# A change to a kernel

A Trainium2 kernel in raw Bass. Each change is traced through the code before it is run; then its result is given, and at the end why.

## The inputs

From the reference program:

~~~python
D_MODEL = 1024
BATCH = 1
SEQ = 128
DEPTH = 1
DEC_BATCH = 1
DEC_SEQ = 1024
PAST_LEN = 128
GRID_W = 64
D_MIX = D_MODEL
N_HEADS_A = 4
HEAD_DIM_A = 64
V_DIM_A = 2 * HEAD_DIM_A
D_ATTN = N_HEADS_A * V_DIM_A
D_RG = D_MIX - D_ATTN
RG_BLOCKS = 8
RG_BLOCK_W = D_RG // RG_BLOCKS
RG_C = 8.0
CONV_W = 4
CONV_PAD_LEFT = 2
D_FF = 2816
N_MOD = 9
D_IN = 3 * D_ATTN + 2 * D_RG
ROPE_BASE = 10000.0
QBLOCK = 128
EPS = 1e-6
kernel_name = 'hymba_diffattn_rglru_macaron_dit_step'
_drawn_inputs = setup_inputs
def setup_inputs(seed: int = 0) -> dict:
    key = jax.random.key(seed)
    ks = jax.random.split(key, 32)
    f32 = jnp.float32
    nrm = lambda kk, shape, s: jax.random.normal(kk, shape, f32) * s
    a0 = jax.random.uniform(ks[24], (DEPTH, 2, D_RG), f32, 0.9, 0.999)
    return {
        'x_prompt': nrm(ks[0], (BATCH, SEQ, D_MODEL), 1.0),
        'x_sample': nrm(ks[1], (DEC_BATCH, DEC_SEQ, D_MODEL), 1.0),
        'cache_attn_k': nrm(ks[2], (DEC_BATCH, DEPTH, PAST_LEN, N_HEADS_A, 2 * HEAD_DIM_A), 1.0),
        'cache_attn_v': nrm(ks[3], (DEC_BATCH, DEPTH, PAST_LEN, N_HEADS_A, V_DIM_A), 1.0),
        'state_rglru': nrm(ks[4], (DEC_BATCH, DEPTH, 2, D_RG), 0.5),
        'c': nrm(ks[5], (DEC_BATCH, D_MODEL), 1.0),
        'c_ctx': nrm(ks[6], (D_MODEL,), 1.0),
        'norm_g': 1.0 + nrm(ks[7], (DEPTH, 3, D_MODEL), 0.01),
        'w_mod': nrm(ks[8], (DEPTH, D_MODEL, N_MOD * D_MODEL), D_MODEL ** -0.5),
        'b_mod': nrm(ks[9], (DEPTH, N_MOD * D_MODEL), 0.01),
        'ffn_w_gate': nrm(ks[10], (DEPTH, 2, D_MODEL, D_FF), D_MODEL ** -0.5),
        'ffn_w_up': nrm(ks[11], (DEPTH, 2, D_MODEL, D_FF), D_MODEL ** -0.5),
        'ffn_w_down': nrm(ks[12], (DEPTH, 2, D_FF, D_MODEL), D_FF ** -0.5),
        'w_in': nrm(ks[13], (DEPTH, D_MODEL, D_IN), D_MODEL ** -0.5),
        'w_out': nrm(ks[14], (DEPTH, D_MIX, D_MODEL), D_MIX ** -0.5),
        'diff_lambda': nrm(ks[15], (DEPTH, 4, HEAD_DIM_A), 0.1),
        'subln_g': 1.0 + nrm(ks[16], (DEPTH, V_DIM_A), 0.01),
        'conv_w': nrm(ks[17], (DEPTH, CONV_W, D_RG), CONV_W ** -0.5),
        'conv_b': nrm(ks[18], (DEPTH, D_RG), 0.01),
        'rg_w_r': nrm(ks[19], (DEPTH, 2, RG_BLOCKS, RG_BLOCK_W, RG_BLOCK_W), RG_BLOCK_W ** -0.5),
        'rg_b_r': nrm(ks[20], (DEPTH, 2, D_RG), 0.01),
        'rg_w_i': nrm(ks[21], (DEPTH, 2, RG_BLOCKS, RG_BLOCK_W, RG_BLOCK_W), RG_BLOCK_W ** -0.5),
        'rg_b_i': nrm(ks[22], (DEPTH, 2, D_RG), 0.01),
        'rg_lambda': jnp.log(a0) - jnp.log1p(-a0),
        'final_g': 1.0 + nrm(ks[23], (D_MODEL,), 0.01),
    }
def setup_inputs(seed=0):
    import zlib
    import numpy as np
    out = dict(_drawn_inputs(seed))
    spreads = {}
    factors = {'cache_attn_k': 36.832,
     'cache_attn_v': 32.208,
     'state_rglru': 13.732,
     'norm_g': 5.923,
     'b_mod': 2.69,
     'subln_g': 200.0,
     'conv_b': 13.313,
     'rg_b_r': 48.387,
     'rg_b_i': 35.796,
     'final_g': 197.181}
    for name, (base, spread) in spreads.items():
        noise = np.random.default_rng([zlib.crc32(name.encode()), seed]).standard_normal(out[name].shape)
        drawn = base * np.exp(spread * noise) if base else spread * noise
        out[name] = __import__('jax').numpy.asarray(drawn.astype(out[name].dtype))
    for name, factor in factors.items():
        out[name] = (out[name] * factor).astype(out[name].dtype)
    return out
~~~

## The kernel

This version passes the check below. Parts that the changes do not touch are left out, as marked.

~~~python
import math
from contextlib import ExitStack
import numpy as np
import concourse.bass as bass
from concourse import mybir
F32 = mybir.dt.float32
F32R = mybir.dt.float32r
ACT = mybir.ActivationFunctionType
ALU = mybir.AluOpType
AX = mybir.AxisListType
P = 128
D = 1024
KT = D // P
CTX = 128
LAT = 1024
T = CTX + LAT
CH = 384
NC = T // CH
FF = 2816
FT = FF // P
NG = FT // 2
NH = 4
DH = 64
RGT = 4
NB_MOD = 18
PRE = NB_MOD - NG
SLOTS = 5
EPS = 1e-6
KEY_TILES = [1] + [9] * 8
GROUP0 = [0] + [1 + 3 * t for t in range(9)]
GROUPS = GROUP0[9]
MIX_ORDER = (4, 5, 6, 7, 0, 1, 2, 3)
LAM_INIT = 0.8 - 0.6 * math.exp(0.0)
KEYS = T + 128
GRID_W = 64
XC = (0, 7)
def chunk(c):
    return slice(c * CH, (c + 1) * CH)
def conds(c):
    if c == 0:
        return [(0, 0, CTX), (1, CTX, CH)]
    return [(1, c * CH, (c + 1) * CH)]
def build(nc, a, out):
    ctx = ExitStack()
    with ctx:
        def sem(name):
            return ctx.enter_context(nc.semaphore(name))
        def sb(name, shape, dt=F32, stack=ctx):
            return stack.enter_context(nc.sbuf_tensor("sb_" + name, shape, dt))
# ... lines 50 to 65 left out
        tmp = sb("tmp", [P, 4, CH])
# ... lines 67 to 90 left out
        wiH = sb("wiH", [P, 2, 1024], F32R, mid)
        wiL = sb("wiL", [P, 2, 1024], F32R, mid)
# ... lines 93 to 97 left out
            cosT = sb("cosT", [P, LAT], F32, s)
            sinT = sb("sinT", [P, LAT], F32, s)
            swp = sb("swp", [P, LAT], F32, s)
# ... lines 101 to 107 left out
            rec = sb("rec", [P, 3, 2], F32, s)
# ... lines 109 to 123 left out
        xd = nc.dram_tensor("x_spilled", [KT, P, T], F32, kind="Internal").ap()
        ps = ctx.enter_context(nc.psum_tensor("ps", [P, 8, 512], F32))
# ... lines 126 to 157 left out
        m_ready = sem("m_ready")
        m_ev = sem("m_ev")
        v_ready = sem("v_ready")
        v_ev = sem("v_ev")
        xc_ready = sem("xc_ready")
        gate_ready = sem("gate_ready")
        gate_ev = sem("gate_ev")
        rg_a = sem("rg_a")
        rg_e = sem("rg_e")
        rg_m = sem("rg_m")
        rg_s = sem("rg_s")
        rg_y = sem("rg_y")
        gelu = sem("gelu")
        rg_out = sem("rg_out")
        acst = sem("acst")
        outs = sem("outs")
        lam_p = sem("lam_p")
        lam_e = sem("lam_e")
        roped = sem("roped")
        pp_hi = sem("pp_hi")
        pp_lo = sem("pp_lo")
        s_ready = sem("s_ready")
        mx_ready = sem("mx_ready")
        e_done = sem("e_done")
        pd_ready = sem("pd_ready")
        t_ready = sem("t_ready")
        t_hi = sem("t_hi")
        t_lo = sem("t_lo")
        o_ready = sem("o_ready")
        o_half = sem("o_half")
        o_done = sem("o_done")
        o_ss = sem("o_ss")
        o_sd = sem("o_sd")
        o_nrm = sem("o_nrm")
        ot_ready = sem("ot_ready")
        mix_hi = sem("mix_hi")
        mix_lo = sem("mix_lo")
        xback = sem("xback")
# ... lines 196 to 199 left out
        y_out = sem("y_out")
        gw = tmp[:].rearrange("p a b -> p (a b)")[:, 0:1024]
        SMALLS = ((cin[:], "c"), (bmod[:], "bmod"), (ng[:], "ng"), (fg[:], "fg"), (convw[:], "convw"),
                  (convb[:], "convb"), (gbias[:], "gbias"), (glam[:, 0], "glam"), (h0[:], "h0"),
                  (subg[:], "subg"), (sel[:], "sel"))
        N_SMALL = 16 * len(SMALLS)
        N_ACST = 16 * 6
        FIRST = {"g0": 3, "u0": 4}
# ... lines 208 to 211 left out
        used_in = [2 * NG, 2 * NG, 2 * NG, 2 * NG, 2 * NG]
        used_wo = [used_in[0] + 8, used_in[1] + 8, used_in[2] + 2, used_in[3] + 2, used_in[4]]
        used_f2 = [used_wo[0] + 4, used_wo[1] + 4, used_wo[2]]
        def nth(z, item, i):
            slot, j = (F1, F2)[z][item]
            base = used_f1[slot] if z == 0 else used_f2[slot] + (slot > 0)
            return slot, i * 2 + (base + j)
        def stats_bank(z, c):
            return 4 + c if z == 0 else 7
        def first(z, item):
            if z == 0:
                return FIRST[item], 0
            slot = {"g0": 1, "u0": 2}[item]
            return slot, used_f2[slot]
        blk = ctx.enter_context(nc.Block())
        def alone(eng):
            eng.sem_inc(passed[eng is nc.vector], 1)
        @blk.sync
        def _(sp):
            def load_raw(slot, n, src):
                sp.wait_ge(raw_used[slot], n + 1)
                sp.dma_start(raw[:, slot], src).then_inc(raw_full[slot], 16)
            def ffn_loads(z, i, last):
                if z == 0:
                    for q in range(4):
                        load_raw(*nth(z, f"m{q}", i), a["w_mod"][i + PRE, q])
                load_raw(*nth(z, "g1", i), a["w_gate"][i * 2 + (z * FT + 1)])
                load_raw(*nth(z, "u1", i), a["w_up"][i * 2 + (z * FT + 1)])
                load_raw(*nth(z, "d0", i), a["w_down"][i * 2 + z * FT])
                load_raw(*nth(z, "d1", i), a["w_down"][i * 2 + (z * FT + 1)])
                if not last:
                    load_raw(*nth(z, "g0", i), a["w_gate"][i * 2 + (z * FT + 2)])
                    load_raw(*nth(z, "u0", i), a["w_up"][i * 2 + (z * FT + 2)])
# ... lines 245 to 269 left out
            sp.wait_ge(rg_out, RGT)
            sp.dma_start(out["h"], hout[:]).then_inc(outs, 16)
            for dst, name in ((cosT, "cos"), (sinT, "sin"), (vc, "vc"), (ident, "ident")):
                sp.dma_start(dst[:], a[name]).then_inc(acst, 16)
            sp.dma_start(kc[:], a["kc"].rearrange("h p t -> p h t")).then_inc(acst, 16)
            sp.dma_start(dl[:].rearrange("p a b -> p (a b)"), a["dl"].partition_broadcast(P)).then_inc(acst, 16)
            with sp.Fori(0, 3) as i:
                for f in range(2):
                    load_raw(f, i + (used_in[f] + 5), a["w_in"][i * 2 + (10 + f)])
            sp.wait_ge(v_ev, 18)
            sp.dma_start(out["v"], v[:, 0]).then_inc(outs, 16)
            sp.wait_ge(m_ev, 6 + 16 * NC)
            sp.dma_start(out["k"].rearrange("h p t -> p h t"), x[:, 4:8, 0:CTX]).then_inc(outs, 16)
            load_raw(0, used_wo[0], a["w_out"][0])
            load_raw(1, used_wo[1], a["w_out"][1])
            sp.wait_ge(outs, 48)
            sp.wait_ge(spilled, 16 * KT)
            sp.wait_ge(pp_lo, (NH - 1) * 5 + 3)
            for k in range(KT):
                sp.dma_start(x[:, k], xd[k]).then_inc(xback, 16)
            with sp.Fori(0, 3) as i:
                for f in range(2):
                    load_raw(f, i + (used_wo[f] + 1), a["w_out"][i * 2 + (2 + f)])
            load_raw(*first(1, "g0"), a["w_gate"][FT])
            load_raw(*first(1, "u0"), a["w_up"][FT])
            with sp.Fori(0, NG - 1) as i:
                ffn_loads(1, i, False)
            ffn_loads(1, NG - 1, True)
            for c in range(NC):
                for k in range(KT):
                    sp.wait_ge(y_done, c * KT + k + 1)
                    sp.dma_start(out["y"][k, :, chunk(c)], x[:, k, chunk(c)]).then_inc(y_out, 16)
            sp.wait_ge(y_out, 16 * NC * KT)
        @blk.tensor
        def _(pe):
            for z in range(2):
                pe.sem_inc(ffn[z]["u"], 6)
                pe.sem_inc(ffn[z]["d"], 24)
            def three(o, wH, wL, xH, xL, begin, end):
                pe.matmul(o, wH, xH, start=begin, stop=False)
                pe.matmul(o, wH, xL, start=False, stop=False)
                return pe.matmul(o, wL, xH, start=False, stop=end)
            def stats(z, c, tiles=range(KT)):
                for k in tiles:
                    pe.wait_ge(nrm[z]["sq"], c * KT + k + 1)
                    if k == 0 and c > 0 and z > 0:
                        pe.wait_ge(nrm[z]["sd"], c)
                    pe.matmul(ps[:, stats_bank(z, c), 0:CH], ones[:], tmp[:, k % 2], start=k == 0,
                              stop=k == KT - 1).then_inc(nrm[z]["sq_used"], 1)
            def mod_partial(src, used):
                for kk in range(2):
                    for q in range(4):
                        m = pe.matmul(ps[32 * q:32 * q + 32, 7, :], cs[:, 2 * q + kk, :], src[:, q, kk * 512:(kk + 1) * 512],
                                      start=kk == 0, stop=kk == 1, tile_position=(0, 32 * q))
                        if kk == 1 and q == 3:
                            m.then_inc(mod_prod, 1)
                        elif kk == 1 and used:
                            m.then_inc(raw_used[q], 1)
            def mod_total():
                for n in range(4):
                    m = pe.matmul(ps[:, 7, 2 * n:2 * n + 2], modp[:, n * P:(n + 1) * P], sel[:], start=True, stop=True)
                m.then_inc(mod_sum, 1)
            def mod_block(b):
                if b < PRE:
                    pe.wait_ge(staged[b], 16)
                else:
                    mod_raw_full(b - PRE)
                if b:
                    pe.wait_ge(mod_done, b)
                mod_partial(stage[b] if b < PRE else raw, b >= PRE)
                pe.wait_ge(mod_copy, b + 1)
                mod_total()
            def mod_raw_full(i):
                for q in range(4):
                    slot, n = nth(0, f"m{q}", i)
                    pe.wait_ge(raw_full[slot], n * 16 + 16)
# ... lines 346 to 352 left out
            def ffn_pe(z, i, between=None):
# ... lines 354 to 360 left out
                for f in range(2):
                    for c in range(NC):
                        b = (f * NC + c) % 2
                        o = i * 6 + (f * NC + c)
                        if c == 0:
                            for w in "gu":
                                slot, n = nth(z, f"{w}{f}", i)
                                pe.wait_ge(raw_used[slot], n + 2 if f else n)
                        pe.wait_ge(s["silu"], o + 1)
                        if between is None or f:
# ... lines 371 to 381 left out
                        m.then_inc(s["u"], 1)
                        if with_mod and f == 0 and c == 0:
                            pe.wait_ge(mod_copy, i + (PRE + 1))
                            mod_total()
                        if between is not None and f == 0:
                            between(c)
                for w in ("d0", "d1"):
                    slot, n = nth(z, w, i)
                    pe.wait_ge(raw_used[slot], n + 2)
                for c in range(NC):
                    pe.wait_ge(s["hidlo"], i * 6 + (6 + c))
                    for t in range(KT):
# ... lines 394 to 398 left out
                        m.then_inc(s["d"], 1)
                        if last and c == 2:
                            stats(2 * z + 1, 1, (t,))
                    if last and c == 1:
                        if z == 0:
                            pe.wait_ge(mod_done, NB_MOD)
                        stats(2 * z + 1, 0)
            def first_mods(c):
                if c < 2:
                    mod_block(4 + 2 * c)
                    mod_block(5 + 2 * c)
            ffn_pe(0, 0, first_mods)
            with pe.Fori(1, NG - 1) as i:
                ffn_pe(0, i)
            ffn_pe(0, NG - 1)
            def in_chunk(e, c, o, slot_n):
                f = e % 2 if isinstance(e, int) else e[1]
                b = o % 6 if isinstance(o, int) else f * NC + c
                pe.wait_ge(raw_used[f], slot_n + 2)
                pe.wait_ge(m_ev, o + 1)
                for k in range(KT):
                    if e in (0, 2):
                        pe.wait_ge(nrm[1]["h"], c * KT + k + 1)
                    m = three(ps[:, b, 0:CH], wiH[:, f, k * P:(k + 1) * P], wiL[:, f, k * P:(k + 1) * P],
                              hH[:, k, chunk(c)], hL[:, k, chunk(c)], k == 0, k == KT - 1)
                m.then_inc(m_ready, 1)
            def gates(j):
                pe.wait_ge(xc_ready, j + 1)
                for n in range(12):
                    c, g = n % NC, n // NC
                    w = slice((j * 4 + g) * DH, (j * 4 + g + 1) * DH)
                    if j * 12 + n >= 2:
                        pe.wait_ge(gate_ev, j * 12 + n - 1)
                    for r in (slice(0, DH), slice(DH, P)):
                        m = pe.matmul(ps[r, 6 + n % 2, 0:CH], gw[r, w], x[r, XC[j % 2], chunk(c)], start=True, stop=True,
                                      tile_position=(r.start, r.start))
                    m.then_inc(gate_ready, 1)
            for c in range(NC):
                for f in range(2):
                    in_chunk(f, c, 2 * c + f, used_in[f])
# ... lines 439 to 449 left out
            for hf in range(2):
# ... lines 451 to 454 left out
                for t in range(T // P):
# ... lines 456 to 459 left out
                    for k in range(KT):
                        wv = slice((k % 4) * 256, (k % 4 + 1) * 256)
                        m = three(ps[:, n % 6, 0:256], hH[:, k, tk], hL[:, k, tk], wiH[:, k // 4, wv], wiL[:, k // 4, wv],
                                  k == 0, k == KT - 1)
                    m.then_inc(v_ready, 1)
# ... lines 465 to 469 left out
            def scores(q, m):
                k0, k1 = (0, CTX) if q == 0 else (CTX, KEYS)
                r = slice(m * DH, (m + 1) * DH)
                for c in range(-(-(k1 - k0) // CH)):
                    w = min(CH, k1 - k0 - c * CH)
                    kk = slice(k0 + c * CH, k0 + c * CH + w)
                    for j, (A, B) in enumerate(((qH, kH), (qH, kL), (qL, kH))):
                        mm = pe.matmul(ps[:, 3 * m + c, 0:w], A[r, q * P:(q + 1) * P], B[r, kk],
                                       start=j == 0, stop=j == 2, tile_position=(m * DH, 0))
                mm.then_inc(s_ready, 1)
            def group(hd, t, g):
                nk = KEY_TILES[t]
                if 3 * g >= nk:
                    return
                if g == 0:
                    pe.wait_ge(pd_ready, hd * 9 + (t + 1))
                pe.wait_ge(t_lo, hd * GROUPS + (GROUP0[t] + g + 1))
                for k in range(3 * g, min(3 * g + 3, nk)):
                    m = pe.transpose(ps[:, 6, (k % 3) * P:(k % 3 + 1) * P], pr[:, t % 2, 0, k * P:(k + 1) * P],
                                     ident[:])
                m.then_inc(t_ready, 1)
            def values(hd, t):
                nk = KEY_TILES[t]
                pe.wait_ge(t_lo, hd * GROUPS + (GROUP0[t + 1] + 1))
                pe.wait_ge(o_done, hd * 9 + (t + 2))
                for k in range(nk):
                    rhs = vHL[:, 0 if t == 0 else 1 + k].rearrange("p a b -> p (a b)")
                    pe.matmul(ps[:, 7, 0:256], pTH[:, t % 2, k], rhs, start=k == 0, stop=False)
                    m = pe.matmul(ps[:, 7, 0:256], pTL[:, t % 2, k], rhs, start=False, stop=k == nk - 1)
                m.then_inc(o_ready, 1)
            pe.wait_ge(m_ev, 6 + 48)
            pe.wait_ge(acst, N_ACST)
            with pe.Fori(0, NH) as hd:
                pe.wait_ge(pp_lo, hd * 5 + 3)
# ... lines 504 to 517 left out
            def out_chunk(i, c, between=None):
                for f in range(2):
                    pe.wait_ge(raw_used[f], i + (used_wo[f] + 2))
                    pe.wait_ge(w_x, i * 6 + (c * 2 + f + 1))
                    for n, k in enumerate(MIX_ORDER):
                        m = three(ps[:, f * NC + c, 0:CH], wiH[:, f, k * P:(k + 1) * P], wiL[:, f, k * P:(k + 1) * P],
                                  hH[:, k, chunk(c)], hL[:, k, chunk(c)], n == 0, n == KT - 1)
                        if n == KT - 1:
                            m.then_inc(w_ready, 1)
                        if between is not None:
                            between(f * KT + n)
            for c in range(NC):
                for hd in range(NH):
                    n = c * NH + hd
                    pe.wait_ge(o_nrm, n + 1)
                    if n >= 2:
                        pe.wait_ge(mix_lo, (n - 2) // NH * KT + RGT + (n - 2) % NH + 1)
                    for k in range(3):
                        m = pe.transpose(ps[:, 6 + n % 2, k * P:(k + 1) * P], v[:, c * 3 + k, hd * P:(hd + 1) * P],
# ... lines 537 to 555 left out
        def _(act):
# ... lines 557 to 559 left out
            act.sem_inc(o_ss, 1)
            def cast(dst, slot, n, free=None):
                act.wait_ge(raw_full[slot], n * 16 + 16)
                if free is not None:
                    act.wait_ge(*free)
                act.activation(dst, raw[:, slot], ACT.Copy).then_inc(w_hi, 1)
            def squares(z, c, ready, tiles=range(KT)):
                s = nrm[z]
                for k in tiles:
                    act.wait_ge(*ready(c, k))
                    n = c * KT + k
                    if n >= 2:
                        act.wait_ge(s["sq_used"], n - 1)
                    act.activation(tmp[:, k % 2], x[:, k, chunk(c)], ACT.Square).then_inc(s["sq"], 1)
            def root(z, c):
                s = nrm[z]
                act.wait_ge(s["sq_used"], (c + 1) * KT)
                if c > 0:
                    act.wait_ge(s["h"], c * KT)
                act.activation(rstd[:], ps[:, stats_bank(z, c), 0:CH], ACT.Sqrt, bias=eps[:, 0:1]).then_inc(s["sd"], 1)
            def h_hi(z, c, tiles=range(KT)):
                s = nrm[z]
                for k in tiles:
                    act.wait_ge(s["hf"], c * KT + k + 1)
                    for cond, b, e in conds(c):
                        m = act.activation(hH[:, k, b:e], tmp[:, 2 + k % 2, b - c * CH:e - c * CH], ACT.Identity,
                                           bias=mod[:, 3 * z * KT + k, cond:cond + 1])
                    m.then_inc(s["hi"], 1)
# ... lines 588 to 601 left out
            def mod_evac(b, used):
                act.wait_ge(mod_prod, b + 1)
                if used:
                    act.sem_inc(raw_used[3], 1)
                act.activation(modp[:], ps[:, 7, :], ACT.Copy).then_inc(mod_copy, 1)
# ... lines 607 to 625 left out
            for b in range(6, PRE + 1):
                mod_evac(b, b == PRE)
            def ffn_act(z, i, last, with_mod=True):
                s = ffn[z]
                def hidden(f, c):
                    o = i * 6 + (f * NC + c)
                    b = (f * NC + c) % 2
                    act.wait_ge(s["g"], o + 1)
                    act.wait_ge(s["prod"], o + 1)
                    act.activation(tmp[:, b], ps[:, b, 0:CH], ACT.Silu).then_inc(s["silu"], 1)
                    act.wait_ge(s["prod"], o + 3)
                    act.wait_ge(s["d"], i * 24 + 8 * (c + 1))
                    act.activation(hidH[:, f, chunk(c)], tmp[:, 2 + b], ACT.Copy).then_inc(s["hidhi"], 1)
                if z == 0 and with_mod:
                    mod_evac(i + PRE, True)
# ... lines 641 to 660 left out
            def in_evac(dst, o):
                act.wait_ge(m_ready, o + 1)
                act.activation(dst, ps[:, o % 6, 0:CH], ACT.Copy).then_inc(m_ev, 1)
# ... lines 664 to 672 left out
            def v_evac(n):
                act.wait_ge(v_ready, n + 1)
                act.activation(v[:, n % 9, n // 9 * 256:(n // 9 + 1) * 256], ps[:, n % 6, 0:256],
                               ACT.Copy).then_inc(v_ev, 1)
            act.wait_ge(spilled, 16 * KT)
            act.wait_ge(nrm[1]["h"], NC * KT)
            for j in range(RGT):
# ... lines 680 to 693 left out
                def roots(j=j):
                    for d in range(2):
                        act.wait_ge(rg_m, 2 * j + d + 1)
                        act.activation(x[:, 1 + 2 * d], x[:, 1 + 2 * d], ACT.Sqrt).then_inc(rg_s, 1)
                if j < 2:
                    for e in (4 + 2 * j, 5 + 2 * j):
                        for c in range(NC):
                            in_evac(xg[:, e - 4, chunk(c)], e * NC + c)
                            if e % 2 == 0 and c == 1:
                                roots()
                        if e < 6:
                            cast(wiH[:, e % 2], e % 2, e // 2 + 1 + used_in[e % 2])
                        else:
                            cast(wiH[:, e - 6], e - 4, used_in[e - 4])
                else:
                    for t in range(9):
                        v_evac((j - 2) * 9 + t)
                        if t == 3:
                            roots()
                    for kk in range(2):
                        if j == 2:
                            cast(wiH[:, kk], 2 + kk, used_in[2 + kk] + 1)
                        else:
                            cast(wiH[:, kk], kk, used_in[kk] + 4)
            for j in range(RGT):
                act.activation(xg[:, j], xg[:, j], ACT.Gelu_apprx_tanh).then_inc(gelu, 1)
            act.wait_ge(rg_y, RGT)
            def qk_pair(i, last):
                for f in range(2):
                    for c in range(NC):
                        act.wait_ge(m_ready, i * 6 + (24 + f * NC + c + 1))
                        alone(act)
                        act.activation(x[:, i * 2 + f, chunk(c)], ps[:, f * NC + c, 0:CH], ACT.Copy).then_inc(m_ev, 1)
                    if not last:
                        cast(wiH[:, f], f, i + (used_in[f] + 5))
            with act.Fori(0, 3) as i:
                qk_pair(i, False)
            qk_pair(3, True)
            act.wait_ge(m_ev, 6 + 48)
            act.wait_ge(m_ready, 48)
            for e in range(2):
                cast(wiH[:, e], e, used_wo[e])
            act.wait_ge(acst, N_ACST)
            act.wait_ge(lam_p, 1)
            act.activation(lams[:, 2:4], lams[:, 0:2], ACT.Exp).then_inc(lam_e, 1)
            def p_hi(hd, t, g):
                w = min(3, KEY_TILES[t] - 3 * g)
                if w > 0:
                    act.wait_ge(t_ready, hd * GROUPS + (GROUP0[t] + g + 1))
                    act.activation(pTH[:, t % 2, 3 * g:3 * g + w].rearrange("p k n -> p (k n)"), ps[:, 6, 0:w * P],
                                   ACT.Copy).then_inc(t_hi, 1)
            def exps(hd, n, m):
                act.wait_ge(mx_ready, hd * 18 + (2 * n + m + 1))
                if n == 0:
                    src, dst = ps[:, 3 * m, 0:CTX], pr[:, 0, m, 0:CTX]
                else:
                    src = ps[:, 3 * m:3 * m + 3, 0:CH]
                    dst = pr[:, n % 2, m].rearrange("p (c t) -> p c t", c=NC)
                act.activation(dst, src, ACT.Exp, bias=nmx[:, n % 2, m:m + 1],
                               accum_out=sums[:, n % 3, m:m + 1]).then_inc(e_done, 1)
            def split_qk(hd):
                act.activation(kH[:, 0:T], x[:, hd + 4], ACT.Copy).then_inc(pp_hi, 1)
                act.activation(kH[:, T:KEYS], kc[:, hd], ACT.Copy).then_inc(pp_hi, 1)
                act.activation(qH[:], x[:, hd], ACT.Copy, scale=DH ** -0.5).then_inc(pp_hi, 1)
            def split_v(hd):
                act.activation(vHL[:, 0:9, 0], v[:, :, bass.ds(hd * P, P)], ACT.Copy).then_inc(pp_hi, 1)
                act.activation(vHL[:, 9, 0], vc[:, bass.ds(hd * P, P)], ACT.Copy).then_inc(pp_hi, 1)
            def head(hd, last):
                for n in range(12):
                    for m in range(2):
                        if 0 < n < 10:
                            p_hi(hd, n - 1, m)
                        if n < 9:
                            exps(hd, n, m)
                    if n == 0:
                        split_v(hd)
                    if n == 9 and not last:
                        split_qk(hd + 1)
                    if 2 <= n < 11:
                        t = n - 2
                        act.wait_ge(o_ready, hd * 9 + (t + 1))
                        act.wait_ge(o_done, hd * 9 + (t + 1))
                        act.activation(tmp[:, t % 2, 0:P], ps[:, 7, 0:P], ACT.Copy,
                                       scale=rec[:, t % 3, 0:1]).then_inc(o_half, 1)
                    if 0 < n < 10:
                        p_hi(hd, n - 1, 2)
                    if n >= 3:
                        t = n - 3
                        act.wait_ge(o_done, hd * 9 + (t + 3))
                        act.wait_ge(o_ss, hd * 9 + (t + 1))
                        alone(act)
                        act.activation(tmp[:, 2, 0:P], v[:, t, bass.ds(hd * P, P)], ACT.Square,
                                       accum_out=ss[:, hd, t:t + 1]).then_inc(o_ss, 1)
            act.wait_ge(roped, KT)
            split_qk(0)
            with act.Fori(0, NH - 1) as hd:
                head(hd, False)
            head(NH - 1, True)
            act.wait_ge(o_ss, 1 + NH * 9)
            act.activation(ss[:], ss[:], ACT.Sqrt, bias=eps[:, 0:1], scale=1.0 / P).then_inc(o_sd, 1)
            for c in range(NC):
                for k in MIX_ORDER:
                    if k < NH:
                        n = c * NH + k
                        act.wait_ge(ot_ready, n + 1)
                        act.activation(hH[:, k, chunk(c)], ps[:, 6 + n % 2, 0:CH], ACT.Copy,
                                       scale=subg[:, 0:1]).then_inc(mix_hi, 1)
                    else:
                        act.activation(hH[:, k, chunk(c)], xr[:, k - 4, chunk(c)], ACT.Copy).then_inc(mix_hi, 1)
            with act.Fori(0, 3) as i:
                for f in range(2):
                    cast(wiH[:, f], f, i + (used_wo[f] + 1), (w_ready, i * 6 + (5 + f)))
            act.wait_ge(mix_lo, NC * KT)
            for j, w in enumerate(("g0", "u0")):
                cast(guH[0][:, j].rearrange("p k n -> p (k n)"), *first(1, w))
            norm(2, lambda c, k: (w_x, 6 + 18 + 2 * c + (k - 5 if k > 5 else 0)))
            with act.Fori(0, NG - 1) as i:
                ffn_act(1, i, False)
            ffn_act(1, NG - 1, True)
            norm(3, lambda c, k: (ffn[1]["x"], 3 + (NG - 1) * 24 + c * KT + k + 1))
        @blk.vector
        def _(dve):
            chain = [0]
            def link(ins):
                chain[0] += 1
                ins.then_inc(step, 1)
                dve.wait_ge(step, chain[0])
            def lo(dst, slot, n, hi, count):
                dve.wait_ge(w_hi, count)
                dve.tensor_tensor(dst, raw[:, slot], hi.bitcast(F32), ALU.subtract).then_inc(raw_used[slot], 1)
            def flat(w):
                return w.rearrange("p k n -> p (k n)")
            for s in range(SLOTS):
                dve.sem_inc(raw_used[s], 1)
            for z in range(2):
                dve.sem_inc(ffn[z]["prod"], 2)
                dve.sem_inc(ffn[z]["x"], 3)
                dve.sem_inc(ffn[z]["hidlo"], 2)
            dve.sem_inc(t_lo, 1)
            dve.sem_inc(o_done, 2)
            dve.sem_inc(w_x, 6)
# ... lines 835 to 859 left out
            def mod_add(b):
                dve.wait_ge(mod_sum, b + 1)
                at = slice(4 * b, 4 * b + 4) if isinstance(b, int) else bass.ds(b * 4, 4)
                dve.tensor_tensor(mod[:, at], ps[:, 7, 0:8].rearrange("p (n c) -> p n c", c=2), bmod[:, at],
                                  ALU.add).then_inc(mod_done, 1)
            def scale_of(z):
                s = mod[:, (3 * z + 1) * KT:(3 * z + 2) * KT]
                link(dve.scalar_tensor_tensor(s, s, 1.0, ng[:, z], ALU.add, ALU.mult))
            def gate_of(z):
                s = mod[:, (3 * z + 2) * KT:(3 * z + 3) * KT]
                link(dve.tensor_scalar(s, s, 0.5, None, ALU.mult))
# ... lines 871 to 874 left out
                def part(k, b, e):
                    return tmp[:, 2 + k % 2, b - c * CH:e - c * CH]
                def lo_part(k):
                    dve.wait_ge(s["hi"], c * KT + k + 1)
                    for cond, b, e in conds(c):
                        m = dve.scalar_tensor_tensor(hL[:, k, b:e], part(k, b, e), mod[:, 3 * z * KT + k, cond:cond + 1],
                                                     hH[:, k, b:e].bitcast(F32), ALU.add, ALU.subtract)
                    m.then_inc(s["h"], 1)
# ... lines 883 to 897 left out
            def final(c, between=None):
                dve.wait_ge(nrm[3]["sd"], c + 1)
                link(dve.reciprocal(rstd[:], rstd[:]))
                for k in range(KT):
                    xt = x[:, k, chunk(c)]
                    dve.scalar_tensor_tensor(xt, xt, fg[:, k:k + 1], rstd[:], ALU.mult, ALU.mult).then_inc(y_done, 1)
                    if between is not None:
                        between(k)
                dve.wait_ge(y_done, (c + 1) * KT)
                dve.sem_inc(nrm[3]["h"], KT)
# ... lines 908 to 923 left out
            gate_of(0)
            def ffn_dve(z, i, last, w0, with_mod=True):
                s = ffn[z]
                gate = (3 * 2 * z + 2) * KT
                def hidden(f, c):
                    o = i * 6 + (f * NC + c)
                    b = (f * NC + c) % 2
                    dve.wait_ge(s["silu"], o + 3)
                    dve.wait_ge(s["hidlo"], o + 1)
                    dve.wait_ge(s["u"], o + 7)
                    dve.tensor_tensor(tmp[:, 2 + b], ps[:, 2 + b, 0:CH], tmp[:, b], ALU.mult).then_inc(s["prod"], 1)
                    dve.wait_ge(s["hidhi"], o + 1)
                    dve.tensor_tensor(hidL[:, f, chunk(c)], tmp[:, 2 + b], hidH[:, f, chunk(c)].bitcast(F32),
                                      ALU.subtract).then_inc(s["hidlo"], 1)
                def weights(dst_lo, dst_hi, item, j):
                    slot, n = nth(z, item, i)
                    lo(dst_lo, slot, n, dst_hi, i * 6 + (w0 + j))
                def add(c, t):
                    dve.wait_ge(s["d"], i * 24 + (c * KT + t + 25))
                    for cond, b, e in conds(c):
                        m = dve.scalar_tensor_tensor(x[:, t, b:e], ps[:, 4 + (c * KT + t) % 3, b - c * CH:e - c * CH],
                                                     mod[:, gate + t, cond:cond + 1], x[:, t, b:e],
                                                     ALU.mult, ALU.add)
                    m.then_inc(s["x"], 1)
# ... lines 948 to 984 left out
            def conv(j):
                xc = x[:, XC[j % 2]]
                dve.wait_ge(m_ev, 12 if j < 2 else 6 + 3 * (j + 1))
                link(dve.tensor_scalar(xc, xr[:, j], convw[:, j, 2:3], convb[:, j:j + 1], ALU.mult, ALU.add))
                for tap, off in ((0, -2), (1, -1), (3, 1)):
                    for b, end in ((0, CTX), (CTX, T)):
                        lo_t, hi_t = max(b, b - off), min(end, end - off)
                        link(dve.scalar_tensor_tensor(xc[:, lo_t:hi_t], xr[:, j, lo_t + off:hi_t + off],
                                                      convw[:, j, tap:tap + 1], xc[:, lo_t:hi_t], ALU.mult, ALU.add))
                dve.sem_inc(xc_ready, 1)
# ... lines 995 to 1000 left out
            for j in range(RGT):
# ... lines 1002 to 1005 left out
                for d in range(2):
                    dve.wait_ge(rg_e, 2 * j + d + 1)
                    link(dve.tensor_tensor(xr[:, j], x[:, 5 + d], x[:, 5 + d], ALU.mult))
                    dve.scalar_tensor_tensor(x[:, 1 + 2 * d], xr[:, j], 1.0, x[:, 1 + 2 * d], ALU.add,
                                             ALU.mult).then_inc(rg_m, 1)
                    dve.wait_ge(rg_m, 2 * j + d + 1)
                if j + 1 < RGT:
                    conv(j + 1)
                for d in range(2):
                    dve.wait_ge(rg_s, 2 * j + d + 1)
                    bx, r = x[:, 2 + 2 * d], x[:, 1 + 2 * d]
                    link(dve.tensor_tensor(bx, r, bx, ALU.mult))
                    for b, end, init in ((0, CTX, 0.0), (CTX, T, h0[:, j, d:d + 1])):
                        s = slice(b, end) if d == 0 else slice(end - 1, b - 1 if b else None, -1)
                        link(dve.tensor_tensor_scan(x[:, 1 + 2 * d, s], x[:, 5 + d, s], x[:, 2 + 2 * d, s], init,
                                                    ALU.mult, ALU.add))
                    last_t = CTX - 1 if d == 0 else 0
                    link(dve.tensor_copy(hout[:, j, d:d + 1], x[:, 1 + 2 * d, last_t:last_t + 1]))
                dve.tensor_tensor(xr[:, j], x[:, 1], x[:, 3], ALU.add).then_inc(rg_y, 1)
                for kk in range(2):
                    lo(wiL[:, kk], kk if j in (0, 3) else 2 + kk, None, wiH[:, kk], whi_in + 7 + 2 * j + kk)
            for j in range(RGT):
                dve.wait_ge(gelu, j + 1)
                dve.wait_ge(rg_y, j + 1)
                dve.tensor_tensor(xr[:, j], xr[:, j], xg[:, j], ALU.mult).then_inc(rg_out, 1)
            dve.wait_ge(acst, N_ACST)
            for j in range(2):
                link(dve.tensor_tensor(dl[:, 2 * j], dl[:, 2 * j], dl[:, 2 * j + 1], ALU.mult))
                link(dve.tensor_reduce(lams[:, j:j + 1], dl[:, 2 * j], AX.X, ALU.add))
            dve.sem_inc(lam_p, 1)
            swap = [(p + 16) % 32 for p in range(32)]
            for e in range(KT):
                if e < 6:
                    lo(wiL[:, e % 2], e % 2, None, wiH[:, e % 2], whi_in + 15 + e)
                dve.wait_ge(m_ev, 6 + 24 + 3 * (e + 1))
                xt = x[:, e, CTX:T]
                link(dve.stream_shuffle(swp[:], xt, swap))
                link(dve.tensor_tensor(xt, xt, cosT[:], ALU.mult))
                link(dve.tensor_tensor(swp[:], swp[:], sinT[:], ALU.mult))
                link(dve.tensor_tensor(xt, xt, swp[:], ALU.add))
            dve.sem_inc(roped, KT)
            whi_wo = whi_in + 20
            for e in range(2):
                lo(wiL[:, e], e, None, wiH[:, e], whi_wo + e + 1)
            dve.wait_ge(lam_e, 1)
            link(dve.tensor_tensor(nlam[:], lams[:, 3:4], lams[:, 2:3], ALU.subtract))
            link(dve.tensor_scalar(nlam[:], nlam[:], -LAM_INIT, None, ALU.add))
            chain0 = chain[0]
            STEPS = 36
            def split_qk(hd):
                for j, (dst, src, hi) in enumerate((
                        (kL[:, 0:T], x[:, hd + 4], kH[:, 0:T]), (kL[:, T:KEYS], kc[:, hd], kH[:, T:KEYS]),
                        (qL[:], x[:, hd], qH[:]))):
                    dve.wait_ge(pp_hi, hd * 5 + (j + 1))
                    if j == 2:
                        m = dve.scalar_tensor_tensor(dst, src, DH ** -0.5, hi.bitcast(F32), ALU.mult, ALU.subtract)
                    else:
                        m = dve.tensor_tensor(dst, src, hi.bitcast(F32), ALU.subtract)
                    m.then_inc(pp_lo, 1)
            def head(hd, last):
                k_in = [0]
                def hlink(ins):
                    k_in[0] += 1
                    ins.then_inc(step, 1)
                    dve.wait_ge(step, hd * STEPS + (chain0 + k_in[0]))
                def maxima(n, m):
                    dve.wait_ge(s_ready, hd * 18 + (2 * n + m + 1))
                    src = ps[:, 3 * m, 0:CTX] if n == 0 else ps[:, 3 * m:3 * m + 3, 0:CH]
                    hlink(dve.tensor_reduce(mx[:, n % 2, m:m + 1], src, AX.X if n == 0 else AX.XY, ALU.max))
                    dve.tensor_scalar(nmx[:, n % 2, m:m + 1], mx[:, n % 2, m:m + 1], -1.0, None,
                                      ALU.mult).then_inc(mx_ready, 1)
                def p_lo(t, g):
                    w = min(3, KEY_TILES[t] - 3 * g)
                    if w > 0:
                        dve.wait_ge(t_hi, hd * GROUPS + (GROUP0[t] + g + 1))
                        at_k = slice(3 * g, 3 * g + w)
                        dve.tensor_tensor(flat(pTL[:, t % 2, at_k]), ps[:, 6, 0:w * P],
                                          flat(pTH[:, t % 2, at_k]).bitcast(F32), ALU.subtract).then_inc(t_lo, 1)
                def difference(t):
                    w = CTX if t == 0 else T
                    r = t % 3
                    dve.wait_ge(e_done, hd * 18 + (2 * t + 2))
                    hlink(dve.reciprocal(rec[:, r], sums[:, r]))
                    hlink(dve.scalar_tensor_tensor(coef[:, r:r + 1], sums[:, r, 0:1], nlam[:, 0:1],
                                                   rec[:, r, 1:2], ALU.mult, ALU.mult))
                    dve.scalar_tensor_tensor(pr[:, t % 2, 0, 0:w], pr[:, t % 2, 1, 0:w], coef[:, r:r + 1],
                                             pr[:, t % 2, 0, 0:w], ALU.mult, ALU.add).then_inc(pd_ready, 1)
                at = bass.ds(hd * P, P)
                def split_v():
                    for j, (dst, src, hi) in enumerate((
                            (vHL[:, 0:9, 1], v[:, :, at], vHL[:, 0:9, 0]), (vHL[:, 9, 1], vc[:, at], vHL[:, 9, 0]))):
                        dve.wait_ge(pp_hi, hd * 5 + (j + 4))
                        dve.tensor_tensor(dst, src, hi.bitcast(F32), ALU.subtract).then_inc(pp_lo, 1)
                for n in range(11):
                    for m in range(2):
                        if n < 9:
                            maxima(n, m)
                        if 0 < n < 10:
                            p_lo(n - 1, m)
                    if n < 9:
                        difference(n)
                    if n == 0:
                        split_v()
                    if n == 9 and not last:
                        split_qk(hd + 1)
                    if n >= 2:
                        t = n - 2
                        dve.wait_ge(o_half, hd * 9 + (t + 1))
                        dve.scalar_tensor_tensor(v[:, t, at], ps[:, 7, P:2 * P], rec[:, t % 3, 0:1], tmp[:, t % 2, 0:P],
                                                 ALU.mult, ALU.add).then_inc(o_done, 1)
                    if 0 < n < 10:
                        p_lo(n - 1, 2)
                assert k_in[0] == STEPS, k_in
            split_qk(0)
            with dve.Fori(0, NH - 1) as hd:
                head(hd, False)
            head(NH - 1, True)
            chain[0] += NH * STEPS
            dve.wait_ge(o_sd, 1)
            link(dve.reciprocal(ss[:], ss[:]))
            def sub_norm(c):
                for hd in range(NH):
                    for t in range(3 * c, 3 * c + 3):
                        o = v[:, t, hd * P:(hd + 1) * P]
                        m = dve.tensor_scalar(o, o, ss[:, hd, t:t + 1], None, ALU.mult)
                    m.then_inc(o_nrm, 1)
            sub_norm(0)
            for c in range(NC):
                for j, k in enumerate(MIX_ORDER):
                    dve.wait_ge(mix_hi, c * KT + j + 1)
                    hi = hH[:, k, chunk(c)].bitcast(F32)
                    if k < NH:
                        m = dve.scalar_tensor_tensor(hL[:, k, chunk(c)], ps[:, 6 + (c * NH + k) % 2, 0:CH], subg[:, 0:1], hi,
                                                     ALU.mult, ALU.subtract)
                    else:
                        m = dve.tensor_tensor(hL[:, k, chunk(c)], xr[:, k - 4, chunk(c)], hi, ALU.subtract)
                    m.then_inc(mix_lo, 1)
                    if j == RGT - 1 and c + 1 < NC:
                        sub_norm(c + 1)
            def w_add(i, c, f):
                dve.wait_ge(w_ready, i * 6 + (2 * c + f + 1))
                for cond, b, e in conds(c):
                    xt = x[:, i * 2 + f, b:e]
                    m = dve.scalar_tensor_tensor(xt, ps[:, f * NC + c, b - c * CH:e - c * CH],
                                                 mod[:, i * 2 + (5 * KT + f), cond:cond + 1], xt, ALU.mult, ALU.add)
                m.then_inc(w_x, 1)
            dve.wait_ge(xback, 16 * KT)
            with dve.Fori(0, 3) as i:
                for c in range(NC):
                    for f in range(2):
                        w_add(i, c, f)
                        if c == NC - 1:
                            lo(wiL[:, f], f, None, wiH[:, f], i * 2 + (whi_wo + 3 + f))
            whi_f2 = whi_wo + 8
            for j, w in enumerate(("g0", "u0")):
                slot, n = first(1, w)
                lo(flat(guL[0][:, j]), slot, n, flat(guH[0][:, j]), whi_f2 + j + 1)
            for c in range(2):
                for f in range(2):
# ... lines 1165 to 1172 left out
def program(nc, shapes):
    a = {name: nc.dram_tensor("in_" + name, list(shape), F32, kind="ExternalInput").ap() for name, shape in shapes.items()}
    out = {name: nc.dram_tensor("out_" + name, list(shape), F32, kind="ExternalOutput").ap()
           for name, shape in (("y", (KT, P, T)), ("k", (NH, P, P)), ("v", (P, 512)), ("h", (P, RGT, 2)))}
    return build(nc, a, out)
def rope_tables():
    n = DH // 4
    inv = (np.float32(10000.0) ** (-np.arange(n, dtype=np.float32) / np.float32(n))).astype(np.float32)
    tok = np.arange(LAT)
    pos = np.stack([tok // GRID_W, tok % GRID_W]).astype(np.float32)
    p = np.arange(P)
    ang = pos[(p % DH) // (DH // 2)] * inv[p % n][:, None]
    sign = np.where(p % (2 * n) < n, -1.0, 1.0).astype(np.float32)[:, None]
    return np.cos(ang).astype(np.float32), (np.sin(ang) * sign).astype(np.float32)
# ... lines 1187 to 1191 left out
    def cols(w, n):
        r, m = w.shape
        return w.reshape(r // P, P, m // n, n).transpose(2, 1, 0, 3)
# ... lines 1195 to 1242 left out
~~~

## The check

Each version is built for the chip and then run in the instruction-level simulator with its race detector on. The run must end, and the outputs must be finite and agree with the reference within bounds. A version can fail by a data race, a semaphore race, a deadlock, NaN or inf, wrong values, a read of memory that it has not written, or a refusal by the build. The simulator fills memory that was never written with NaN and refuses most reads of bytes that still belong to an earlier tile.

## Change 1, to the kernel above

~~~diff
--- before.py
+++ after.py
@@ -173,7 +173,9 @@
         outs = sem("outs")
         lam_p = sem("lam_p")
         lam_e = sem("lam_e")
+        swapped = sem("swapped")
         roped = sem("roped")
+        last_rope = sem("last_rope")
         pp_hi = sem("pp_hi")
         pp_lo = sem("pp_lo")
         s_ready = sem("s_ready")
@@ -300,6 +302,15 @@
                     sp.wait_ge(y_done, c * KT + k + 1)
                     sp.dma_start(out["y"][k, :, chunk(c)], x[:, k, chunk(c)]).then_inc(y_out, 16)
             sp.wait_ge(y_out, 16 * NC * KT)
+        @blk.gpsimd
+        def _(pool):
+            xt = x[:, KT - 1, CTX:T]
+            pool.wait_ge(acst, N_ACST)
+            pool.wait_ge(swapped, 1)
+            pool.tensor_tensor(xt, xt, cosT[:], ALU.mult).then_inc(last_rope, 1)
+            pool.tensor_tensor(swp[:], swp[:], sinT[:], ALU.mult).then_inc(last_rope, 1)
+            pool.wait_ge(last_rope, 2)
+            pool.tensor_tensor(xt, xt, swp[:], ALU.add).then_inc(last_rope, 1)
         @blk.tensor
         def _(pe):
             for z in range(2):
@@ -417,7 +428,7 @@
                 pe.wait_ge(raw_used[f], slot_n + 2)
                 pe.wait_ge(m_ev, o + 1)
                 for k in range(KT):
-                    if e in (0, 2):
+                    if e == 0:
                         pe.wait_ge(nrm[1]["h"], c * KT + k + 1)
                     m = three(ps[:, b, 0:CH], wiH[:, f, k * P:(k + 1) * P], wiL[:, f, k * P:(k + 1) * P],
                               hH[:, k, chunk(c)], hL[:, k, chunk(c)], k == 0, k == KT - 1)
@@ -731,8 +742,6 @@
             qk_pair(3, True)
             act.wait_ge(m_ev, 6 + 48)
             act.wait_ge(m_ready, 48)
-            for e in range(2):
-                cast(wiH[:, e], e, used_wo[e])
             act.wait_ge(acst, N_ACST)
             act.wait_ge(lam_p, 1)
             act.activation(lams[:, 2:4], lams[:, 0:2], ACT.Exp).then_inc(lam_e, 1)
@@ -759,7 +768,7 @@
                 act.activation(vHL[:, 0:9, 0], v[:, :, bass.ds(hd * P, P)], ACT.Copy).then_inc(pp_hi, 1)
                 act.activation(vHL[:, 9, 0], vc[:, bass.ds(hd * P, P)], ACT.Copy).then_inc(pp_hi, 1)
             def head(hd, last):
-                for n in range(12):
+                for n in range(13):
                     for m in range(2):
                         if 0 < n < 10:
                             p_hi(hd, n - 1, m)
@@ -767,27 +776,33 @@
                             exps(hd, n, m)
                     if n == 0:
                         split_v(hd)
-                    if n == 9 and not last:
-                        split_qk(hd + 1)
+                    if n == 9:
+                        if last:
+                            for e in range(2):
+                                cast(wiH[:, e], e, used_wo[e])
+                        else:
+                            split_qk(hd + 1)
+                    if 0 < n < 10:
+                        p_hi(hd, n - 1, 2)
                     if 2 <= n < 11:
                         t = n - 2
                         act.wait_ge(o_ready, hd * 9 + (t + 1))
                         act.wait_ge(o_done, hd * 9 + (t + 1))
                         act.activation(tmp[:, t % 2, 0:P], ps[:, 7, 0:P], ACT.Copy,
                                        scale=rec[:, t % 3, 0:1]).then_inc(o_half, 1)
-                    if 0 < n < 10:
-                        p_hi(hd, n - 1, 2)
-                    if n >= 3:
-                        t = n - 3
+                    if n >= 4:
+                        t = n - 4
                         act.wait_ge(o_done, hd * 9 + (t + 3))
                         act.wait_ge(o_ss, hd * 9 + (t + 1))
                         alone(act)
                         act.activation(tmp[:, 2, 0:P], v[:, t, bass.ds(hd * P, P)], ACT.Square,
                                        accum_out=ss[:, hd, t:t + 1]).then_inc(o_ss, 1)
-            act.wait_ge(roped, KT)
+            act.wait_ge(roped, 1)
             split_qk(0)
-            with act.Fori(0, NH - 1) as hd:
+            with act.Fori(0, NH - 2) as hd:
                 head(hd, False)
+            act.wait_ge(last_rope, 3)
+            head(NH - 2, False)
             head(NH - 1, True)
             act.wait_ge(o_ss, 1 + NH * 9)
             act.activation(ss[:], ss[:], ACT.Sqrt, bias=eps[:, 0:1], scale=1.0 / P).then_inc(o_sd, 1)
@@ -1039,14 +1054,15 @@
                     lo(wiL[:, e % 2], e % 2, None, wiH[:, e % 2], whi_in + 15 + e)
                 dve.wait_ge(m_ev, 6 + 24 + 3 * (e + 1))
                 xt = x[:, e, CTX:T]
+                if e == KT - 1:
+                    dve.stream_shuffle(swp[:], xt, swap).then_inc(swapped, 1)
+                    break
                 link(dve.stream_shuffle(swp[:], xt, swap))
                 link(dve.tensor_tensor(xt, xt, cosT[:], ALU.mult))
                 link(dve.tensor_tensor(swp[:], swp[:], sinT[:], ALU.mult))
                 link(dve.tensor_tensor(xt, xt, swp[:], ALU.add))
-            dve.sem_inc(roped, KT)
+            dve.sem_inc(roped, 1)
             whi_wo = whi_in + 20
-            for e in range(2):
-                lo(wiL[:, e], e, None, wiH[:, e], whi_wo + e + 1)
             dve.wait_ge(lam_e, 1)
             link(dve.tensor_tensor(nlam[:], lams[:, 3:4], lams[:, 2:3], ALU.subtract))
             link(dve.tensor_scalar(nlam[:], nlam[:], -LAM_INIT, None, ALU.add))
@@ -1096,29 +1112,35 @@
                             (vHL[:, 0:9, 1], v[:, :, at], vHL[:, 0:9, 0]), (vHL[:, 9, 1], vc[:, at], vHL[:, 9, 0]))):
                         dve.wait_ge(pp_hi, hd * 5 + (j + 4))
                         dve.tensor_tensor(dst, src, hi.bitcast(F32), ALU.subtract).then_inc(pp_lo, 1)
-                for n in range(11):
+                for n in range(12):
                     for m in range(2):
                         if n < 9:
                             maxima(n, m)
                         if 0 < n < 10:
                             p_lo(n - 1, m)
+                        if m == 0 and n >= 3:
+                            t = n - 3
+                            dve.wait_ge(o_half, hd * 9 + (t + 1))
+                            dve.scalar_tensor_tensor(v[:, t, at], ps[:, 7, P:2 * P], rec[:, t % 3, 0:1],
+                                                     tmp[:, t % 2, 0:P], ALU.mult, ALU.add).then_inc(o_done, 1)
+                    if 0 < n < 10:
+                        p_lo(n - 1, 2)
                     if n < 9:
                         difference(n)
                     if n == 0:
                         split_v()
-                    if n == 9 and not last:
-                        split_qk(hd + 1)
-                    if n >= 2:
-                        t = n - 2
-                        dve.wait_ge(o_half, hd * 9 + (t + 1))
-                        dve.scalar_tensor_tensor(v[:, t, at], ps[:, 7, P:2 * P], rec[:, t % 3, 0:1], tmp[:, t % 2, 0:P],
-                                                 ALU.mult, ALU.add).then_inc(o_done, 1)
-                    if 0 < n < 10:
-                        p_lo(n - 1, 2)
+                    if n == 9:
+                        if last:
+                            for e in range(2):
+                                lo(wiL[:, e], e, None, wiH[:, e], whi_wo + e + 1)
+                        else:
+                            split_qk(hd + 1)
                 assert k_in[0] == STEPS, k_in
             split_qk(0)
-            with dve.Fori(0, NH - 1) as hd:
+            with dve.Fori(0, NH - 2) as hd:
                 head(hd, False)
+            dve.wait_ge(last_rope, 3)
+            head(NH - 2, False)
             head(NH - 1, True)
             chain[0] += NH * STEPS
             dve.wait_ge(o_sd, 1)
~~~

### Trace

1. The hunks, in order.
- New semaphores `swapped` and `last_rope`.
- A GpSimd block does the last three rope operations on `x[:, 7, CTX:T]` and `swp`.
- `in_chunk` waits on `nrm[1]["h"]` only for `e == 0`.
- ACT: the `wiH` casts for `w_out` move into the last head at n = 9. The head runs 13 trips, `p_hi(.., 2)` precedes the half output, and the square uses t = n-4. `roped` is waited at 1, and `last_rope` 3 is waited before head 2.
- DVE: the rope at e = 7 ends after the shuffle, and `roped` rises by 1. The `lo` of `w_out` moves to n = 9 of the last head. The output for t = n-3 sits after `p_lo(n-1, 0)`, `p_lo(n-1, 2)` comes before `difference(n)`, and the head runs 12 trips.

2. Are the Pool operands legal and written? All are fp32 SBUF tiles on 128 partitions, with no PSUM, and the Trainium skill (GPSIMD Engine Reference) lists elementwise `tensor_tensor` there as merely slow. `cosT` and `sinT` arrive under `acst`: four DMAs, `kc` and `dl` make 6 × 16 = 96 = `N_ACST`. `x[:, 7]` is evacuated by ACT, and DVE waits `m_ev` 6+24+24 = 54 before the shuffle. Its completion raises `swapped`, so the Pool wait covers both the ACT write and the shuffle.

3. Are the three Pool instructions ordered? The two multiplies touch different tiles. The add follows `pool.wait_ge(last_rope, 2)`, which needs both increments, since the third belongs to the add itself. The same skill page warns that consecutive Pool instructions are no barrier between cores; this wait supplies one for the only dependent read.

4. Who reads `x[:, 7]` afterwards? `split_qk(hd)` reads `x[:, hd + 4]`, so only hd = 3. The loop `Fori(0, 2)` covers heads 0 and 1, whose n = 9 splits heads 1 and 2 (`x[:, 5]`, `x[:, 6]`). Head 2 splits head 3, and ACT and DVE both wait `last_rope` 3 first. The output DMA reads `x[:, 4:8, 0:CTX]`, disjoint from CTX:T. The reload from `xd` waits `pp_lo` 18, reached only after the DVE part of `split_qk(3)`. Closed.

5. Is `roped` 1 enough? Tiles 0 to 6 end in `link`, which waits for completion, before `sem_inc`. The printed waiter asks for 1. A waiter in an omitted line still asking for `KT` would stall, but none is printed.

6. Could `swp`, `cosT` or `sinT` share bytes with something written by heads 0 or 1? They now live until `last_rope` 3. They and `rec` are entered on the name `s` at the same indentation, and `rec` is used by the attention. That suggests one lifetime, so no overlap with the attention tiles. Lines 101 to 107 are left out, so this stays a residual risk.

7. Does removing the `e == 2` wait expose `hH` or `hL`? The calls for e = 0 run for c = 0, 1, 2 and wait up to 24 on the same PE queue, before any e = 2 call. Nothing is lost.

8. The step count. Four `link`s vanish at e = 7, and `chain0` is read afterwards, so numbering follows. In a head, `maxima` gives 18 and `difference` gives 2 × 9 = 18, so the assert at 36 holds. Heads 2 and 3 use integers with the same formula.

9. The moved weights. ACT casts at n = 9 of head 3, in the old `w_hi` order, with no other cast between; DVE waits `whi_wo + e + 1`. `act.wait_ge(m_ready, 48)` still guards the old PE reads of `wiH`. The first two raw loads of `w_out`, which the moved casts read, are issued before the sync queue's `pp_lo` wait, and their own wait is for earlier `raw_used`. PE `out_chunk` waits `used_wo[f] + 2`, which the moved `lo` supplies. No cycle.

10. Output indices. DVE: n = 3 gives t = 0, n = 7 gives t = 4, n = 11 gives t = 8. ACT half: n = 2..10 gives t = 0..8. Square: n = 4..12 gives t = 0..8. With `o_done` starting at 2, the square's `hd*9 + t + 3` means output t is complete. Its `o_ss` wait serialises the squares, and 1 + 36 ends them.

11. Is `rec` overwritten too early? At n = 3, output 0 reads `rec[:, 0]` after `o_half` 1, so ACT's read is finished. `difference(3)` writes `rec[:, 0]` later in the same trip, after a `maxima` whose step is waited. At n = 8, output 5 reads slot 2 and `difference(8)` then writes slot 2. Placing the output after `difference(n)` would have been wrong; the printed order is right. `sums[:, 0]` is rewritten by `exps(3)` after `mx_ready`, which follows `difference(0)`.

12. Is `tmp[:, t % 2]` safe? Half t waits for output t-2. Across heads, t = 8 and the next t = 0 share slot 0, and that wait alone covers only output 7. But `values(hd+1, 0)` waits `(hd+1)*9 + 2`, meaning output 8 finished, and the half waits its `o_ready`. ACT's square 8 at n = 12 also waits for it. Closed.

13. PSUM banks. Bank 7: ACT reads after `o_ready`, DVE after `o_half`, and PE's next `values` after `o_done`. Bank 6: `p_lo` follows `t_hi`, and the next `group` follows `t_lo`. The engine pairs in banks 6 and 7 never meet.

14. Can the delayed output stall PE? `values(t)` needs output t-1, which DVE now performs in trip t+2 after `scores(t+2, 0)` and `group(t+1, 0)`. With `values(n-2)` after `group(n-1, 0)` in PE's trip n, for n = 4 values 2 needs output 1, which needs scores 4 and group 3, both already issued. On either side of `group(n-1, 2)` it works. Before `scores(n, 0)` it would be a deadlock. The PE loop body is left out (lines 504 to 517), so the printed lines do not decide this.

15. Other waits in that cycle. ACT's `p_hi(n-1, 2)` before half n-2 needs only `group(n-1, 2)`, which needs no half n-2. DVE's `p_lo(n-1, 2)` before `difference(n)` needs ACT past `exps(n, 1)`, which needs `maxima(n, 1)`, already issued. At n = 9 DVE splits after `p_lo(8, 2)`; ACT split earlier in its own trip.

16. Next-head buffers. ACT overwrites `kH` and `qH` at n = 9 after `mx_ready` for scores 8, hence after PE's reads. DVE has seen the same `s_ready`. `vHL` is rewritten at the next n = 0, after `o_ready` for t = 8. Safe.

17. Weighing. No printed line yields a fault. The riskiest new access is Pool's in-place write of `x[:, 7]`, closed by `swapped` before it and by `last_rope` 3 on ACT and DVE before head 2. What remains is PE's hidden placement of `values` (a deadlock if early) and the hidden lifetime of `swp`. The output's position, exactly after `p_lo(n-1, 0)` and before `difference(n)`, fits a PE order that works. The forecast is a pass.

Verdict before the run: it passes the check (chance of passing: 79 in 100).

### Result

The version failed with a data race.

~~~text
RaceCondition: Single-core race (core 0)
WRITE(sb_v) without proper synchronization with prior op READ(sb_v) that updates outs to 32, but this WRITE only waited on outs >= 16. The prior op is SDMA packets on HWDGE queue of SP (qSPDynamicHW) engines 0,1,2,3,4,5,6,7,8,9,10,11,12,13,14,15 (#172 on engine 0).
Prior Instruction I-238 :  SP DMACopy wait:S[v_ev]>=18 out=[dt.float32@out_v_set:[[512, 128], [1, 512]]] in=[dt.float32@sb_v_set:[[4608, 128], [1, 512]]] queue=qSPDynamicHW mode=Copy oob_is_err=True cce_op=AluOpType.bypass single_packet=False ant_dge_precooked=True  update:S[outs]+=16
Current Instruction I-9720 : DVE TensorScalarPtr wait:S[o_half]>=R[DVE_tmp_9717] out=[dt.float32@sb_v_set:R[DVE_tmp_9625][[4608, 128], [1, 128]]] in=[dt.float32@ps_set+3712:[[4096, 128], [1, 128]], dt.float32@sb_rec_set:[[6, 128], [1, 1]], dt.float32@sb_tmp_set:[[1536, 128], [1, 128]]] op0=AluOpType.mult reverse0=False op1=AluOpType.add reverse1=False apply_transpose=False is_tensor_scalar_addr=False is_scalar_tensor_tensor=True is_tensor_tensor_scan=False negate_second_output=False  update:S[o_done]++1
~~~

## Trying a fix

The prior op I-238 is SP's DMA of `v[:, 0]` to `out["v"]`, which raises `outs` from 16 to 32. I-9720 is the DVE output write to `v[:, t, at]`, which overwrites those bytes at t = 0; nothing makes it wait for that DMA's read. Its known `outs` of 16 is the earlier `out["h"]` DMA, covered by later `w_in` loads. Before the change, DVE's `lo` of `w_out` ran ahead of the heads and waited through `w_hi` and `raw_full` for loads queued behind the `v` DMA. Within a ring a later write follows an earlier read, so `v` had been read. Moving those `cast` and `lo` lines to n = 9 of the last head removed that order. DVE needs a direct completion wait before its first output. It must be 48: `k` shares `outs`, so 32 could mix partial counts.

~~~diff
--- before.py
+++ after.py
@@ -1064,4 +1064,5 @@
             dve.sem_inc(roped, 1)
             whi_wo = whi_in + 20
+            dve.wait_ge(outs, 48)
             dve.wait_ge(lam_e, 1)
             link(dve.tensor_tensor(nlam[:], lams[:, 3:4], lams[:, 2:3], ALU.subtract))
~~~

At `outs` 48 all three output DMAs have completed, so every later DVE write of `v` follows the read. No cycle arises: the `k` DMA needs `m_ev` 54, which DVE has already waited for at e = 7, and the `w_in` loads before it need only `lo` calls already issued. No printed increment exceeds 48. The `k` source is rewritten only after SP's own wait. The hidden PE placement of `values` and the lifetime of `swp` remain risks. Chance of passing: 86 in 100.

The patched version passed the check.

The pass bears out that the missing order was on the read of `v[:, 0]`, and it shows that the hidden `values` order and the life of `swp` hold in the simulator; the patched version was not run on a chip. The patch cures the fault. DVE now also waits for the `k` DMA, and does so before head 0, though `v` is first overwritten at n = 3. The completion wait is one way to give the order, not the only one: a wait on DVE for a later load whose writes follow the `v` reads on the same rings, as before the change, would also do. No line of the change is undone.

## Why change 1 failed

The rule is from the Trainium skill's DMA page: a completion semaphore at its full count orders a DMA, and within one queue of one engine a later descriptor's completion shows that an earlier one has finished reading. Before the change, the early `w_out` casts gave the second kind of order. A chip has the same unordered pair, so a late DMA would export altered `v`.

The trace in hindsight. Step 9 was incomplete. It checked the moved weights for `w_hi` order, `wiH` reuse and a cycle, and concluded "No cycle". It never listed what else the early `cast` and `lo` waits carried.

Step 10 checked the indices of `v[:, t, at]` but did not ask who else reads `v`. The printed `sp.dma_start(out["v"], v[:, 0])`, whose only printed completion wait is `sp.wait_ge(outs, 48)` on SP, showed a reader that DVE did not wait for. Step 4 looked at the neighbouring `out["k"]` DMA and stopped there.

Step 17's "No printed line yields a fault" is therefore false, and so is its account of what remains, which names only the place of `values` and the lifetime of `swp`. The deadlock feared in step 14 and the `swp` overlap of step 6 do not arise in the simulator: the patched version keeps those lines and passes.

To carry over. When a block that waits for a later DMA on a queue is moved past a phase, list every earlier DMA on that queue whose source that phase overwrites, and check that each read is still ordered before the overwrite, by a wait for that DMA's full completion count or by a wait for a later DMA whose writes follow that read on every ring it used.
